# A change to a kernel

A Trainium2 kernel in Tile. Each change is traced through the code before it is run; then its result is given, and at the end why.

## The inputs

From the reference program:

~~~python
D_MODEL = 2048
BATCH = 1
SEQ = 256
DEPTH = 1
ATT_HEADS = 8
ATT_KV_HEADS = 2
HEAD_DIM = 128
IDX_HEADS = 8
IDX_DIM = 64
TOPK_MAX = 256
Q_BLOCK = 128
ROPE_THETA = 10000.0
ATT_SCALE = HEAD_DIM ** -0.5
IDX_SCALE = (IDX_HEADS * IDX_DIM) ** -0.5
HG_HEADS = 8
HG_KEY_DIM = 128
HG_VAL_DIM = 128
HG_CHUNK = 64
N_GROUPS = 4
EXPERTS_PER_GROUP = 8
N_EXPERTS = N_GROUPS * EXPERTS_PER_GROUP
EXPERT_FF = D_MODEL // 4
EPS = 1e-6
IN_SPLITS = (ATT_HEADS * HEAD_DIM, ATT_KV_HEADS * HEAD_DIM, ATT_KV_HEADS * HEAD_DIM,
             IDX_HEADS * IDX_DIM, IDX_DIM, IDX_HEADS,
             HG_HEADS * HG_KEY_DIM, HG_HEADS * HG_KEY_DIM, HG_HEADS * HG_VAL_DIM, HG_HEADS * HG_VAL_DIM,
             D_MODEL, D_MODEL)
IN_WIDTH = sum(IN_SPLITS)
kernel_name = 'hybrid_dsa_hgrn2_hmoe_block'
_first_inputs = setup_inputs
_narrow_inputs = setup_inputs
~~~

The reference program's inputs, by name, type and shape:

~~~text
x: float32 [1, 256, 2048]
c: float32 [1, 2048]
positions: int32 [1, 256]
w_ada: float32 [1, 2048, 12288]
b_ada: float32 [1, 12288]
g_norm1: float32 [1, 2048]
w_in: float32 [1, 2048, 10312]
g_head: float32 [1, 8, 128]
hg_lower_bounds: float32 [2, 1024]
w_attn_up: float32 [1, 1024, 2048]
w_hgrn_up: float32 [1, 1024, 2048]
w_out: float32 [1, 2048, 2048]
g_norm2: float32 [1, 2048]
w_router_group: float32 [1, 2048, 4]
b_router_group: float32 [1, 4]
w_router_expert: float32 [1, 2048, 32]
b_router_expert: float32 [1, 32]
w_exp_gate: float32 [1, 32, 2048, 512]
w_exp_up: float32 [1, 32, 2048, 512]
w_exp_down: float32 [1, 32, 512, 2048]
g_final: float32 [2048]
~~~

## The kernel

This version passes the check below. Parts that the changes do not touch are left out, as marked.

~~~python
from contextlib import ExitStack
import numpy as np
import concourse.bass as bass
from concourse import mybir
F32 = mybir.dt.float32
F32R = mybir.dt.float32r
I32 = mybir.dt.int32
AF = mybir.ActivationFunctionType
OP = mybir.AluOpType
AX = mybir.AxisListType
PSUM = bass.MemoryType.PSUM
D = 2048
S = 256
KT = D // 128
EPS = 1e-6
ATT_SCALE = 128 ** -0.5
IDX_SCALE = 512 ** -0.5
TOPK = 64
NEG = -1.0e30
LOWEST = -3.0e38
TAKEN = -3.3e38
C_HQ, C_HF, C_HI, C_HOG, C_GA, C_GH = 2120, 3144, 4168, 5192, 6216, 8264
N_EXP, CAP, FF = 32, 64, 512
R2 = 5
def _two_pi():
    parts, rest = [], 2 * np.pi
    for _ in range(2):
        m, e = np.frexp(rest)
        p = float(np.ldexp(np.floor(m * 4096), e - 12))
        parts.append(p)
        rest -= p
    return parts + [float(np.float32(rest))]
TWO_PI = _two_pi()
K_ID, K_IOTA, K_KEEP = 0, 128, 192
K_U, K_V, K_SU, K_NC, K_INV, K_CH, K_N = 192, 320, 448, 576, 704, 800, 802
# ... lines 36 to 38 left out
    same = (i[:, None] // 64) == (i[None, :] // 64)
# ... lines 40 to 44 left out
    for c0, dim in ((K_INV, 128), (K_INV + 64, 64)):
# ... lines 46 to 50 left out
class Block:
    def __init__(self, nc, tc, a, tap=None):
        self.nc, self.tc, self.a = nc, tc, a
        self.tap = tap or (lambda name, ap: None)
        with ExitStack() as ctx:
            self.ctx = ctx
            self.cst = ctx.enter_context(tc.tile_pool(name="cst", bufs=1))
            self.big = ctx.enter_context(tc.tile_pool(name="big", bufs=1))
            self.psum = ctx.enter_context(tc.tile_pool(name="ps", bufs=1, space=PSUM))
            self.n = 0
            self.sec = "a"
            with tc.tile_pool(name="dense", bufs=1, reuse_waits="tile") as self.dn:
# ... lines 63 to 69 left out
            with tc.tile_pool(name="moe", bufs=1, reuse_waits="tile") as self.moe:
                self.experts()
    def name(self, s):
        self.n += 1
        return f"{self.sec}_{s}{self.n}"
    def t8(self, shape, dt=F32):
        return self.big.tile(shape, dt, name=self.name("t8"), tag="t8", bufs=8)
    def t2(self, shape, dt=F32, tag="t2"):
        return self.dn.tile(shape, dt, name=self.name("t2"), tag=tag, bufs=25)
    def t1(self, shape, dt=F32):
        return self.dn.tile(shape, dt, name=self.name("t1"), tag="t1", bufs=6)
    def sm(self, shape, dt=F32):
        n = int(np.prod(shape[1:]))
        return self.dn.tile(shape, dt, name=self.name("sm"), tag="sm" if n <= 32 else "smm", bufs=48 if n <= 32 else 4)
    def keep(self, shape, dt=F32):
        return self.cst.tile(shape, dt, name=self.name("c"))
    def keepd(self, shape, dt=F32):
        return self.dn.tile(shape, dt, name=self.name("d"))
    def step(self, n=1):
        sec = self.sec
        for _ in range(n):
            while self.side:
                try:
                    next(self.side[0])
                    break
                except StopIteration:
                    self.side.pop(0)
        self.sec = sec
    def acc(self):
        return self.psum.tile([128, 512], F32, name=self.name("acc"), tag="acc", bufs=4)
    def misc(self):
        return self.psum.tile([128, 512], F32, name=self.name("ps"), tag="misc", bufs=3)
    def adabank(self):
        return self.psum.tile([128, 512], F32, name=self.name("ada"), tag="ada", bufs=1)
    def unit(self, src, shape):
        t = self.big.tile(shape, F32, name=self.name("u"), tag="ring", bufs=4)
        self.nc.sync.dma_start(t, src)
        return t
    def rsqrt(self, v, n):
        nc = self.nc
        sh = self.sm([128, 32], I32)
        nc.vector.tensor_scalar(sh[:, :n], v.bitcast(I32), 1, None, op0=OP.logical_shift_right)
        yi = self.sm([128, 32], I32)
        nc.vector.tensor_scalar(yi[:, :n], sh[:, :n], -1.0, float(0x5F3759DF), op0=OP.mult, op1=OP.add)
        y = yi.bitcast(F32)[:, :n]
        t = self.sm([128, 32])
        for _ in range(3):
            nc.vector.tensor_mul(t[:, :n], y, y)
            nc.vector.tensor_mul(t[:, :n], t[:, :n], v)
            nc.vector.tensor_scalar(t[:, :n], t[:, :n], -0.5, 1.5, op0=OP.mult, op1=OP.add)
            nc.vector.tensor_mul(y, y, t[:, :n])
        return y
    def mean_eps(self, ss, n):
        v = self.sm([128, 32])
        self.nc.vector.tensor_scalar(v[:, :ss.shape[-1]], ss, 1.0 / n, EPS, op0=OP.mult, op1=OP.add)
        return v[:, :ss.shape[-1]]
    def split_psum(self, ps, hi, lo, scale=1.0):
        nc = self.nc
        nc.scalar.activation(hi, ps, AF.Copy, scale=scale)
        if scale == 1.0:
            nc.vector.tensor_sub(lo, ps, hi.bitcast(F32))
        else:
            nc.vector.scalar_tensor_tensor(lo, ps, scale, hi.bitcast(F32), op0=OP.mult, op1=OP.subtract)
    def split_w(self, raw, n):
        nc = self.nc
        hi = self.dn.tile([128, 2, n], F32R, name=self.name("wr"), tag="wr", bufs=3)
        lo = self.dn.tile([128, 2, n], F32R, name=self.name("wl"), tag="wl", bufs=3)
        nc.scalar.activation(hi, raw, AF.Copy)
        nc.vector.tensor_sub(lo, raw, hi.bitcast(F32))
        return hi, lo
    def product(self, src, nk, c0, n, left, ps):
        nc = self.nc
        v = src.rearrange("(j p) c -> p j c", p=128)
        for u in range(nk // 4):
            raw = self.unit(v[:, 4 * u:4 * u + 4, c0:c0 + n], [128, 4, n])
            for q in range(2):
                hi, lo = self.split_w(raw[:, 2 * q:2 * q + 2, :], n)
                for jj in range(2):
                    j = 4 * u + 2 * q + jj
                    for t in range(2):
                        lr, ll = left(j, t)
                        self.three(ps[t][:, :n], lr, ll, hi[:, jj, :], lo[:, jj, :], j == 0, j == nk - 1)
            self.next_ada()
            self.step()
    def three(self, out, lr, ll, hi, lo, start, stop):
        mm = self.nc.tensor.matmul
        mm(out, lr, hi, start=start, stop=False)
        mm(out, lr, lo, start=False, stop=False)
        mm(out, ll, hi, start=False, stop=stop)
    def prepare(self):
# ... lines 160 to 164 left out
        crow = self.dn.tile([16, 128], F32, name="crow")
        nc.sync.dma_start(crow, a["c"].rearrange("o (r f) -> (o r) f", f=128))
        nc.sync.dma_start(k, a["consts"][:, 0:K_KEEP])
        rows = self.dn.tile([128, 128], F32, name="rows")
# ... lines 169 to 177 left out
        grow = self.dn.tile([16, 128], F32, name="grow")
        q.dma_start(grow, a["g_final"].rearrange("(r f) -> r f", f=128))
        self.k = k
        self.ident = k[:, K_ID:K_ID + 128]
        self.U, self.V, self.SU, self.NC = [kd[:, i - K_KEEP:i - K_KEEP + 128] for i in (K_U, K_V, K_SU, K_NC)]
# ... lines 183 to 190 left out
        ps = self.misc()
# ... lines 192 to 198 left out
        self.mod = {n: self.keep([128, 16]) for n in ("sc2", "sh2", "gt1", "gt2")}
# ... lines 200 to 205 left out
        ps = self.misc()
# ... lines 207 to 230 left out
        ps = self.misc()
        nc.tensor.transpose(ps[:, :16], grow, self.ident[:16, :16])
        self.gfin = self.keep([128, 16])
# ... lines 234 to 239 left out
        mx = self.t1([8, 128])
# ... lines 241 to 249 left out
        ps = self.misc()
# ... lines 251 to 254 left out
    def ada_turn(self, ps):
        nc = self.nc
        part = self.t2([128, 512])
        nc.scalar.activation(part, ps, AF.Copy)
        tp = self.misc()
        for i in range(4):
            nc.tensor.transpose(tp[:, i * 128:(i + 1) * 128], part[:, i * 128:(i + 1) * 128], self.ident)
        return tp.rearrange("p (i c r) -> p i c r", i=4, c=4)
# ... lines 263 to 279 left out
    def first_columns(self):
# ... lines 281 to 286 left out
        self.zi = [self.dn.tile([128, 584], F32, name=self.name("zi"), tag="zi", bufs=2) for _ in range(2)]
# ... lines 288 to 305 left out
        for g in range(4):
            ps = bank[g]
            v = self.ada_turn(ps)[:, :, :, 0]
            G = self.sm([128, 4, 2])
# ... lines 310 to 352 left out
    def left_h(self, j, t):
        s = slice(t * 128, (t + 1) * 128)
        return self.hr[j // 8][:, j % 8, s], self.hl[j // 8][:, j % 8, s]
    def rope_tables(self):
# ... lines 357 to 359 left out
        for t in range(2):
# ... lines 361 to 379 left out
            self.sin.append(sin)
    def rope(self, z, heads, half, t, c0):
        nc = self.nc
        n = heads * 2 * half
# ... lines 384 to 395 left out
    def attention(self):
# ... lines 397 to 470 left out
        self.yaT = [self.t8([128, 8, 256], F32R) for _ in range(2)]
        for t in range(2):
            nk = 128 * (t + 1)
            for g in range(2):
# ... lines 475 to 481 left out
                P = []
                for i2 in range(2):
# ... lines 484 to 490 left out
                    L = self.t2([128, 2, 256])
# ... lines 492 to 518 left out
        self.tap("yaT", self.yaT[0].bitcast(F32))
    def dense_columns(self, c0):
        ps = [self.acc(), self.acc()]
        self.product(self.a["w_in"][0], KT, c0, 512, self.left_h, ps)
        return ps
    def gate2(self, dst, ps, tmp):
        self.nc.scalar.activation(tmp, ps, AF.Tanh, scale=0.5)
        self.nc.vector.scalar_tensor_tensor(dst, tmp, 1.0, ps, op0=OP.add, op1=OP.mult)
    def middle_columns(self):
        self.sec = "hcol"
        nc, a = self.nc, self.a
        self.og = [[None] * 2 for _ in range(2)]
        self.f = [[None] * 2 for _ in range(2)]
        self.v = [[None] * 2 for _ in range(2)]
        for hh in range(2):
            AB = []
# ... lines 535 to 540 left out
            A, B = AB
# ... lines 542 to 571 left out
    def heads(self, x):
        return x.rearrange("p (h d) -> p h d", d=128)
    def hgrn(self):
# ... lines 575 to 583 left out
        self.yhT = [self.t8([128, 8, 256], F32R) for _ in range(2)]
        state = [None, None]
        late = []
        for hh in range(2):
            for t in range(2):
# ... lines 589 to 611 left out
                T = []
# ... lines 613 to 663 left out
        for t, hh, on, r in late:
# ... lines 665 to 677 left out
    def spread(self, col, ps):
        nc = self.nc
        dg = self.t2([128, 512])
        for i in range(4):
            nc.vector.tensor_scalar(dg[:, i * 128:(i + 1) * 128], self.ident, col[:, i:i + 1], None, op0=OP.mult)
        nc.tensor.matmul(ps, self.ones, dg, start=True, stop=True)
    def gates(self):
        self.sec = "gate"
        self.sig = [[None] * 8 for _ in range(2)]
        for c in range(8):
            ps = self.dense_columns(C_GA + 512 * c)
            for t in range(2):
                g = self.t2([128, 512])
                self.nc.scalar.activation(g, ps[t], AF.Tanh, scale=0.5)
                self.sig[t][c] = g
    def left_of(self, pair):
        def left(j, t):
            s = slice(t * 128, (t + 1) * 128)
            return pair[0][:, j, s], pair[1][:, j, s]
        return left
    def left_m(self, j, t):
        s = slice(t * 128, (t + 1) * 128)
        return self.mT[j // 8][0][:, j % 8, s], self.mT[j // 8][1][:, j % 8, s]
    def merge(self):
        self.sec = "up"
        nc, a = self.nc, self.a
        self.sec = "up"
        self.mT = [[self.t8([128, 8, 256], F32R) for _ in range(2)] for _ in range(2)]
        for c in range(4):
            pa = [self.acc(), self.acc()]
            self.product(a["w_attn_up"][0], 8, 512 * c, 512, self.left_of(self.yaT), pa)
            ph = [self.acc(), self.acc()]
            self.product(a["w_hgrn_up"][0], 8, 512 * c, 512, self.left_of(self.yhT), ph)
            for t in range(2):
                m, m2 = self.sig[t][c], self.sig[t][4 + c]
                nc.vector.scalar_tensor_tensor(m, m, 1.0, pa[t], op0=OP.add, op1=OP.mult)
                nc.vector.scalar_tensor_tensor(m2, m2, 1.0, ph[t], op0=OP.add, op1=OP.mult)
                nc.vector.tensor_add(m, m, m2)
                ps = self.misc()
                for i in range(4):
                    nc.tensor.transpose(ps[:, i * 128:(i + 1) * 128], m[:, i * 128:(i + 1) * 128], self.ident)
                s = slice(t * 128, (t + 1) * 128)
                g, j = c // 2, 4 * (c % 2)
                self.split_psum(self.heads(ps), self.mT[g][0][:, j:j + 4, s], self.mT[g][1][:, j:j + 4, s], scale=0.5)
    def router_weights(self):
        nc, a = self.nc, self.a
        q = nc.gpsimd
        wr = self.keepd([128, KT, 36])
        q.dma_start(wr[:, :, 0:4], a["w_router_group"][0].rearrange("(j p) e -> p j e", p=128))
        q.dma_start(wr[:, :, 4:36], a["w_router_expert"][0].rearrange("(j p) e -> p j e", p=128))
        br = self.keepd([128, 36])
        q.dma_start(br[:, 0:4], a["b_router_group"].to_broadcast([128, 4]))
        q.dma_start(br[:, 4:36], a["b_router_expert"].to_broadcast([128, 32]))
        self.wr, self.br = wr, br
    def router_bias(self):
        nc = self.nc
        sh2, G2 = self.mod["sh2"], self.mod["sc2"]
        nc.vector.tensor_mul(G2, G2, self.cols[:, 112:128])
        tr = self.sm([128, 36])
        nc.vector.tensor_scalar(tr, self.wr[:, 0, :], sh2[:, 0:1], None, op0=OP.mult)
        for j in range(1, KT):
            nc.vector.scalar_tensor_tensor(tr, self.wr[:, j, :], sh2[:, j:j + 1], tr, op0=OP.mult, op1=OP.add)
        ps = self.misc()
        nc.tensor.matmul(ps[:, 0:36], self.ones, tr, start=True, stop=True)
        nc.vector.tensor_add(self.br, self.br, ps[:, 0:36])
        nc.vector.tensor_mul(self.wr, self.wr, G2[:, :, None].to_broadcast([128, KT, 36]))
    def project(self):
# ... lines 745 to 747 left out
        self.x2 = [self.t8([128, D]) for _ in range(2)]
        ss = [self.sm([128, 4]) for _ in range(2)]
        rt = self.misc()
        for c in range(4):
            s = slice(512 * c, 512 * c + 512)
            gp = self.misc()
            self.spread(self.mod["gt1"][:, 4 * c:4 * c + 4], gp)
            gt = self.t2([128, 512])
            nc.scalar.activation(gt, gp, AF.Copy)
            ps = [self.acc(), self.acc()]
            self.product(a["w_out"][0], KT, 512 * c, 512, self.left_m, ps)
            for t in range(2):
                x = self.t2([128, 512])
                nc.gpsimd.dma_start(x, a["x"][0, t * 128:(t + 1) * 128, s])
                x2 = self.x2[t][:, s]
                nc.vector.tensor_mul(x2, ps[t], gt)
                nc.vector.tensor_add(x2, x2, x)
                scr = self.t2([128, 512])
                nc.scalar.activation(scr, x2, AF.Square, accum_out=ss[t][:, c:c + 1])
                tp = self.misc()
                for i in range(4):
                    nc.tensor.transpose(tp[:, i * 128:(i + 1) * 128], x2[:, i * 128:(i + 1) * 128], self.ident)
                xT = self.t2([128, 512])
                nc.vector.tensor_copy(xT, tp)
                for i in range(4):
                    nc.tensor.matmul(rt[:, 64 * t:64 * t + 36], xT[:, i * 128:(i + 1) * 128], self.wr[:, 4 * c + i, :],
                                     start=c == 0 and i == 0 and t == 0, stop=c == 3 and i == 3, skip_group_check=True)
        rstd = self.keep([128, 2])
        v = self.sm([128, 2])
        for t in range(2):
            nc.vector.tensor_reduce(v[:, t:t + 1], ss[t], axis=AX.X, op=OP.add)
        r = self.rsqrt(self.mean_eps(v, D), 2)
        nc.vector.tensor_copy(rstd, r)
        self.rstd = rstd
        self.route(rt)
    def route(self, rt):
        self.sec = "route"
        nc = self.nc
        T = lambda *s: self.sm([128, 2] + list(s))
        B = lambda x, *s: x.to_broadcast([128, 2] + list(s))
        V = nc.vector
        down = self.k[:, K_IOTA:K_IOTA + 8]
        lg = T(36)
        for t in range(2):
            V.scalar_tensor_tensor(lg[:, t, :], rt[:, 64 * t:64 * t + 36], self.rstd[:, t:t + 1], self.br, op0=OP.mult, op1=OP.add)
        self.tap("lg", lg)
        def first(values, n):
            mx = T(1)
            V.tensor_reduce(mx, values, axis=AX.X, op=OP.max)
            eq = T(n)
            V.tensor_tensor(eq, values, B(mx, n), op=OP.is_equal)
            w = T(n)
            V.tensor_scalar(w, down[:, None, 0:n].to_broadcast([128, 2, n]), -1.0, float(n), op0=OP.mult, op1=OP.add)
            V.tensor_mul(w, w, eq)
            m = T(1)
            V.tensor_reduce(m, w, axis=AX.X, op=OP.max)
            V.tensor_tensor(eq, w, B(m, n), op=OP.is_equal)
            return mx, eq
        g = lg[:, :, 0:4]
        gmax, og = first(g, 4)
        eg = T(4)
        V.tensor_sub(eg, g, B(gmax, 4))
        nc.scalar.activation(eg, eg, AF.Exp)
        pg = T(1)
        V.tensor_reduce(pg, eg, axis=AX.X, op=OP.add)
        e8 = T(8)
        tmp = T(8)
        for i in range(4):
            o = B(og[:, :, i:i + 1], 8)
            if i == 0:
                V.tensor_mul(e8, lg[:, :, 4:12], o)
            else:
                V.tensor_mul(tmp, lg[:, :, 4 + 8 * i:12 + 8 * i], o)
                V.tensor_add(e8, e8, tmp)
        m1, o1 = first(e8, 8)
        V.scalar_tensor_tensor(e8, o1, LOWEST, e8, op0=OP.mult, op1=OP.add)
        m2, o2 = first(e8, 8)
        ex = T(1)
        V.tensor_sub(ex, m2, m1)
        nc.scalar.activation(ex, ex, AF.Exp)
        den = T(1)
        V.tensor_scalar(den, ex, 1.0, None, op0=OP.add)
        V.tensor_mul(den, den, pg)
        V.reciprocal(den, den)
        w8 = T(8)
        V.tensor_mul(w8, o2, B(ex, 8))
        V.tensor_add(w8, w8, o1)
        V.tensor_mul(w8, w8, B(den, 8))
        V.tensor_add(o1, o1, o2)
        self.comb = self.keep([128, 2, 32])
        sel = self.keepd([128, 2, 32])
        for i in range(4):
            o = B(og[:, :, i:i + 1], 8)
            V.tensor_mul(sel[:, :, 8 * i:8 * i + 8], o1, o)
            V.tensor_mul(self.comb[:, :, 8 * i:8 * i + 8], w8, o)
        pos = self.misc()
        su = self.SU
        nc.tensor.matmul(pos[:, 0:32], su, sel[:, 0, :], start=True, stop=True)
        nc.tensor.matmul(pos[:, 32:64], su, sel[:, 1, :], start=False, stop=False, skip_group_check=True)
        nc.tensor.matmul(pos[:, 32:64], self.ones, sel[:, 0, :], start=False, stop=True, skip_group_check=True)
        self.pos = self.keep([128, 2, 32])
        V.scalar_tensor_tensor(self.pos, pos[:, 0:64].rearrange("p (t e) -> p t e", t=2), 1.0, sel, op0=OP.add, op1=OP.mult)
        V.tensor_scalar(self.pos, self.pos, -1.0, None, op0=OP.add)
        self.over = self.keep([128, 2, 32])
# ... lines 852 to 855 left out
        ps = self.misc()
        nc.tensor.matmul(ps[:, 0:1], self.ones, cnt, start=True, stop=True)
        self.flag = self.keep([128, 1], I32)
        V.tensor_copy(self.flag, ps[:, 0:1])
        self.tap("pos", self.pos)
        self.tap("comb", self.comb)
        for t in range(2):
            self.tap(f"x2{t}", self.x2[t])
    def slot(self, src, shape):
        tag, pool = self.ring_order[self.ring_i % len(self.ring_order)]
        self.ring_i += 1
        bufs = {"ring": 4, "t8": 8, "ring2": R2}[tag]
        t = pool.tile(shape, F32, name=self.name("u"), tag=tag, bufs=bufs)
        self.nc.sync.dma_start(t, src)
        return t
    def mt(self, shape, tag, bufs):
        return self.moe.tile(shape, F32, name=self.name(tag), tag=tag, bufs=bufs)
    def experts(self):
        self.sec = "moe"
        nc, a = self.nc, self.a
        V = nc.vector
        mm = nc.tensor.matmul
        self.ring_i = 0
        self.ring_order = [("ring", self.big)] * 4 + [("t8", self.big)] * 4 + [("ring2", self.moe)] * R2
        self.y = [self.t8([128, D]) for _ in range(2)]
        iota = self.k[:, K_IOTA:K_IOTA + CAP]
        wg = a["w_exp_gate"][0].rearrange("e (j p) f -> e p j f", p=128)
        wu = a["w_exp_up"][0].rearrange("e (j p) f -> e p j f", p=128)
        wd = a["w_exp_down"][0].rearrange("e (j p) d -> e p j d", p=128)
        for g4 in range(N_EXP // 4):
            P = []
            for t in range(2):
                p = self.mt([128, 4, CAP], "P", 4)
                for i in range(4):
                    e = 4 * g4 + i
                    V.tensor_scalar(p[:, i, :], iota, self.pos[:, t, e:e + 1], self.rstd[:, t:t + 1], op0=OP.is_equal, op1=OP.mult)
                P.append(p.rearrange("p e s -> p (e s)"))
            xg = self.gather(P)
            for pr in range(2):
                e0 = 4 * g4 + 2 * pr
                last = e0 == N_EXP - 2
                ps = self.misc()
                for t in range(2):
                    p = self.mt([128, 2, CAP], "Pc", 4)
                    for i in range(2):
                        V.tensor_scalar(p[:, i, :], iota, self.pos[:, t, e0 + i:e0 + i + 1], self.comb[:, t, e0 + i:e0 + i + 1],
                                        op0=OP.is_equal, op1=OP.mult)
                    nc.tensor.transpose(ps[:, t * 128:(t + 1) * 128], p.rearrange("p e s -> p (e s)"), self.ident)
                sc = self.mt([128, 256], "S", 3)
                V.tensor_copy(sc, ps[:, 0:256])
                gT = []
                for i in range(2):
                    e = e0 + i
                    sl = slice((2 * pr + i) * CAP, (2 * pr + i + 1) * CAP)
                    gu = self.acc()
                    for u in range(4):
                        wgu = [self.slot(w[e, :, 4 * u:4 * u + 4, :], [128, 4, FF]) for w in (wg, wu)]
                        for jj in range(4):
                            j = 4 * u + jj
                            for k in range(2):
                                mm(gu[64 * k:64 * k + 64, :], xg[j][:, sl], wgu[k][:, jj, :], start=j == 0, stop=j == KT - 1,
                                   skip_group_check=True)
                    gs = self.mt([128, FF], "gu", 2)
                    V.tensor_copy(gs, gu)
                    ps = self.misc()
                    for f in range(4):
                        nc.tensor.transpose(ps[:, f * 128:(f + 1) * 128], gs[:, f * 128:(f + 1) * 128], self.ident)
                    v = ps.rearrange("p (f s) -> p f s", f=4)
                    si = self.mt([128, 4, CAP], "si", 2)
                    nc.scalar.activation(si, v[:, :, 0:CAP], AF.Silu)
                    h = self.mt([128, 4, CAP], "hT", 4)
                    V.tensor_mul(h, si, v[:, :, CAP:2 * CAP])
                    gT.append(h)
                for c in range(4):
                    s = slice(512 * c, 512 * c + 512)
                    wdd = [self.slot(wd[e0 + i, :, :, s], [128, 4, 512]) for i in range(2)]
                    yp = self.acc()
                    for f in range(4):
                        for i in range(2):
                            mm(yp[64 * i:64 * i + 64, :], gT[i][:, f, :], wdd[i][:, f, :], start=f == 0, stop=f == 3,
                               skip_group_check=True)
                    ys = self.mt([128, 512], "ys", 3)
                    nc.scalar.activation(ys, yp, AF.Copy)
                    for t in range(2):
                        ps = self.misc()
                        mm(ps, sc[:, t * 128:(t + 1) * 128], ys, start=True, stop=True)
                        if e0 == 0:
                            V.tensor_copy(self.y[t][:, s], ps)
                        else:
                            V.tensor_add(self.y[t][:, s], self.y[t][:, s], ps)
        self.overflow(wg, wu, wd)
        for t in range(2):
            self.tap(f"y{t}", self.y[t])
        self.finish()
    def overflow(self, wg, wu, wd):
        nc, tc = self.nc, self.tc
        V = nc.vector
        mm = nc.tensor.matmul
        n = nc.values_load(self.flag[0:1, 0:1], min_val=0, max_val=2 * S)
        with tc.If(n > 0):
            P = []
            for t in range(2):
                p = self.mt([128, 2, 128], "P", 4)
                V.memset(p, 0.0)
                V.tensor_scalar(p[:, t, :], self.ident, self.rstd[:, t:t + 1], None, op0=OP.mult)
                P.append(p.rearrange("p e s -> p (e s)"))
            xg = self.gather(P)
            with tc.For_i(0, N_EXP, 1) as e:
                pg = [self.acc(), self.acc()]
                pu = [self.acc(), self.acc()]
                one = bass.ds(e, 1)
                for u in range(4):
                    wgu = [self.slot(w[one, :, 4 * u:4 * u + 4, :].rearrange("o p j f -> p (o j) f"), [128, 4, FF]) for w in (wg, wu)]
                    for jj in range(4):
                        j = 4 * u + jj
                        for t in range(2):
                            for k, ps in ((0, pg), (1, pu)):
                                mm(ps[t], xg[j][:, t * 128:(t + 1) * 128], wgu[k][:, jj, :], start=j == 0, stop=j == KT - 1)
                hT = []
                for t in range(2):
                    h = self.mt([128, FF], "ys", 3)
                    nc.scalar.activation(h, pg[t], AF.Silu)
                    V.tensor_mul(h, h, pu[t])
                    ps = self.misc()
                    for f in range(4):
                        nc.tensor.transpose(ps[:, f * 128:(f + 1) * 128], h[:, f * 128:(f + 1) * 128], self.ident)
                    x = self.mt([128, FF], "gu", 2)
                    V.tensor_copy(x, ps)
                    hT.append(x)
                for c in range(4):
                    s = slice(512 * c, 512 * c + 512)
                    w = self.slot(wd[one, :, :, s].rearrange("o p j d -> p (o j) d"), [128, 4, 512])
                    for t in range(2):
                        ps = self.misc()
                        for f in range(4):
                            mm(ps, hT[t][:, f * 128:(f + 1) * 128], w[:, f, :], start=f == 0, stop=f == 3)
                        y = self.y[t][:, s]
                        V.scalar_tensor_tensor(y, ps, self.over[:, t, one], y, op0=OP.mult, op1=OP.add)
    def gather(self, P):
        nc = self.nc
        xg = []
        for j in range(KT):
            ps = self.misc()
            for t in range(2):
                nc.tensor.matmul(ps[:, 0:256], self.x2[t][:, j * 128:(j + 1) * 128], P[t], start=t == 0, stop=t == 1)
            x = self.mt([128, 256], "xg", 22)
            nc.scalar.activation(x, ps[:, 0:256], AF.Identity, scale=self.mod["sc2"][:, j:j + 1], bias=self.mod["sh2"][:, j:j + 1])
            xg.append(x)
        return xg
    def rows_of(self, col):
        dg = self.mt([128, 512], "ys", 3)
        for i in range(4):
            self.nc.vector.tensor_scalar(dg[:, i * 128:(i + 1) * 128], self.ident, col[:, i:i + 1], None, op0=OP.mult)
        ps = self.acc()
        self.nc.tensor.matmul(ps, self.ones, dg, start=True, stop=True)
        return ps
    def finish(self):
        self.sec = "fin"
        nc, a = self.nc, self.a
        V = nc.vector
        ss = [self.mt([128, 4], "ss", 2) for _ in range(2)]
        for c in range(4):
            s = slice(512 * c, 512 * c + 512)
            gp = self.rows_of(self.mod["gt2"][:, 4 * c:4 * c + 4])
            for t in range(2):
                y = self.y[t][:, s]
                V.tensor_mul(y, y, gp)
                V.tensor_add(y, y, self.x2[t][:, s])
                scr = self.mt([128, 512], "ys", 3)
                nc.scalar.activation(scr, y, AF.Square, accum_out=ss[t][:, c:c + 1])
        v = self.mt([128, 2], "s2", 2)
        for t in range(2):
            V.tensor_reduce(v[:, t:t + 1], ss[t], axis=AX.X, op=OP.add)
        self.sm = lambda shape, dt=F32: self.moe.tile(shape, dt, name=self.name("sm"), tag="sm", bufs=8)
        r = self.rsqrt(self.mean_eps(v, D), 2)
        for c in range(4):
            s = slice(512 * c, 512 * c + 512)
            gp = self.rows_of(self.gfin[:, 4 * c:4 * c + 4])
            for t in range(2):
                y = self.y[t][:, s]
                V.scalar_tensor_tensor(y, y, r[:, t:t + 1], gp, op0=OP.mult, op1=OP.mult)
                nc.scalar.dma_start(a["out"][0, t * 128:(t + 1) * 128, s], y)
def body(nc, tc, a, tap=None):
    Block(nc, tc, a, tap)
_INS = ["x", "c", "positions", "w_ada", "b_ada", "g_norm1", "w_in", "g_head", "hg_lower_bounds", "w_attn_up", "w_hgrn_up",
        "w_out", "g_norm2", "w_router_group", "b_router_group", "w_router_expert", "b_router_expert",
        "w_exp_gate", "w_exp_up", "w_exp_down", "g_final"]
def kernel(**inputs):
# ... lines 1044 to 1049 left out
    a = {n: nc.dram_tensor(n, v.shape, mybir.dt.from_np(v.dtype), kind="ExternalInput").ap() for n, v in arrays.items()}
    a["out"] = nc.dram_tensor("out", (1, S, D), F32, kind="ExternalOutput").ap()
# ... lines 1052 to 1056 left out
~~~

## The check

Each version is built for the chip and then run in the instruction-level simulator with its race detector on. The run must end, and the outputs must be finite and agree with the reference within bounds. A version can fail by a data race, a semaphore race, a deadlock, NaN or inf, wrong values, a read of memory that it has not written, or a refusal by the build. The simulator fills memory that was never written with NaN and refuses most reads of bytes that still belong to an earlier tile. Tile gives a tile its slot at its first write; tiles of one tag take their slots in the order in which the code first writes them, while other ready work may be reordered; a deadlock over slots is found when the kernel is built. The race detector takes semaphore waits and drains, with what follows from them, as order. Queue order serves between TensorE's matmuls and transposes, except in the row-tile case below; on another engine it does not order a compute instruction's write after an earlier compute instruction's read, whatever the distance. It also counts as data races, when nothing orders them, two engines on one PSUM bank and 32-partition quadrant, reads included; two matmuls from different row tiles of one tiling mode into one bank and quadrant; and two Pool instructions in which different Q7 cores both read or both write the same 16 partitions, the cores being counted from each operand's start partition. A wait on an engine's compute instruction covers its earlier compute instructions. Most reads of SBUF or PSUM bytes last written under another tensor's name are refused, padding included.

## Change 1, to the kernel above

~~~diff
--- before.py
+++ after.py
@@ -21,7 +21,7 @@
 TAKEN = -3.3e38
 C_HQ, C_HF, C_HI, C_HOG, C_GA, C_GH = 2120, 3144, 4168, 5192, 6216, 8264
 N_EXP, CAP, FF = 32, 64, 512
-R2 = 5
+R2 = 6
 def _two_pi():
     parts, rest = [], 2 * np.pi
     for _ in range(2):
@@ -80,7 +80,7 @@
         return self.dn.tile(shape, dt, name=self.name("t1"), tag="t1", bufs=6)
     def sm(self, shape, dt=F32):
         n = int(np.prod(shape[1:]))
-        return self.dn.tile(shape, dt, name=self.name("sm"), tag="sm" if n <= 32 else "smm", bufs=48 if n <= 32 else 4)
+        return self.dn.tile(shape, dt, name=self.name("sm"), tag="sm" if n <= 32 else "smm", bufs=40 if n <= 32 else 8)
     def keep(self, shape, dt=F32):
         return self.cst.tile(shape, dt, name=self.name("c"))
     def keepd(self, shape, dt=F32):
@@ -114,8 +114,13 @@
         y = yi.bitcast(F32)[:, :n]
         t = self.sm([128, 32])
         for _ in range(3):
-            nc.vector.tensor_mul(t[:, :n], y, y)
-            nc.vector.tensor_mul(t[:, :n], t[:, :n], v)
+            if n <= 2:
+                for i in range(n):
+                    nc.vector.scalar_tensor_tensor(t[:, i:i + 1], y[:, i:i + 1], v[:, i:i + 1], y[:, i:i + 1],
+                                                   op0=OP.mult, op1=OP.mult)
+            else:
+                nc.vector.tensor_mul(t[:, :n], y, y)
+                nc.vector.tensor_mul(t[:, :n], t[:, :n], v)
             nc.vector.tensor_scalar(t[:, :n], t[:, :n], -0.5, 1.5, op0=OP.mult, op1=OP.add)
             nc.vector.tensor_mul(y, y, t[:, :n])
         return y
@@ -704,15 +709,15 @@
         self.sec = "up"
         self.mT = [[self.t8([128, 8, 256], F32R) for _ in range(2)] for _ in range(2)]
         for c in range(4):
-            pa = [self.acc(), self.acc()]
-            self.product(a["w_attn_up"][0], 8, 512 * c, 512, self.left_of(self.yaT), pa)
-            ph = [self.acc(), self.acc()]
-            self.product(a["w_hgrn_up"][0], 8, 512 * c, 512, self.left_of(self.yhT), ph)
-            for t in range(2):
-                m, m2 = self.sig[t][c], self.sig[t][4 + c]
-                nc.vector.scalar_tensor_tensor(m, m, 1.0, pa[t], op0=OP.add, op1=OP.mult)
-                nc.vector.scalar_tensor_tensor(m2, m2, 1.0, ph[t], op0=OP.add, op1=OP.mult)
-                nc.vector.tensor_add(m, m, m2)
+            for k, (w, left) in enumerate((("w_attn_up", self.yaT), ("w_hgrn_up", self.yhT))):
+                ps = [self.acc(), self.acc()]
+                self.product(a[w][0], 8, 512 * c, 512, self.left_of(left), ps)
+                for t in range(2):
+                    m = self.sig[t][4 * k + c]
+                    nc.vector.scalar_tensor_tensor(m, m, 1.0, ps[t], op0=OP.add, op1=OP.mult)
+            for t in range(2):
+                m = self.sig[t][c]
+                nc.vector.tensor_add(m, m, self.sig[t][4 + c])
                 ps = self.misc()
                 for i in range(4):
                     nc.tensor.transpose(ps[:, i * 128:(i + 1) * 128], m[:, i * 128:(i + 1) * 128], self.ident)
@@ -729,6 +734,8 @@
         q.dma_start(br[:, 0:4], a["b_router_group"].to_broadcast([128, 4]))
         q.dma_start(br[:, 4:36], a["b_router_expert"].to_broadcast([128, 32]))
         self.wr, self.br = wr, br
+        self.rev = self.keepd([128, 8])
+        nc.vector.tensor_scalar(self.rev, self.k[:, K_IOTA:K_IOTA + 8], -1.0, 8.0, op0=OP.mult, op1=OP.add)
     def router_bias(self):
         nc = self.nc
         sh2, G2 = self.mod["sh2"], self.mod["sc2"]
@@ -756,19 +763,24 @@
             nc.scalar.activation(gt, gp, AF.Copy)
             ps = [self.acc(), self.acc()]
             self.product(a["w_out"][0], KT, 512 * c, 512, self.left_m, ps)
+            x2 = []
             for t in range(2):
                 x = self.t2([128, 512])
                 nc.gpsimd.dma_start(x, a["x"][0, t * 128:(t + 1) * 128, s])
-                x2 = self.x2[t][:, s]
-                nc.vector.tensor_mul(x2, ps[t], gt)
-                nc.vector.tensor_add(x2, x2, x)
+                x2.append(self.x2[t][:, s])
+                nc.vector.tensor_mul(x2[t], ps[t], gt)
+                nc.vector.tensor_add(x2[t], x2[t], x)
                 scr = self.t2([128, 512])
-                nc.scalar.activation(scr, x2, AF.Square, accum_out=ss[t][:, c:c + 1])
+                nc.scalar.activation(scr, x2[t], AF.Square, accum_out=ss[t][:, c:c + 1])
+            for t in range(2):
                 tp = self.misc()
                 for i in range(4):
-                    nc.tensor.transpose(tp[:, i * 128:(i + 1) * 128], x2[:, i * 128:(i + 1) * 128], self.ident)
+                    nc.tensor.transpose(tp[:, i * 128:(i + 1) * 128], x2[t][:, i * 128:(i + 1) * 128], self.ident)
                 xT = self.t2([128, 512])
-                nc.vector.tensor_copy(xT, tp)
+                if t:
+                    nc.vector.tensor_copy(xT, tp)
+                else:
+                    nc.scalar.activation(xT, tp, AF.Copy)
                 for i in range(4):
                     nc.tensor.matmul(rt[:, 64 * t:64 * t + 36], xT[:, i * 128:(i + 1) * 128], self.wr[:, 4 * c + i, :],
                                      start=c == 0 and i == 0 and t == 0, stop=c == 3 and i == 3, skip_group_check=True)
@@ -783,63 +795,52 @@
     def route(self, rt):
         self.sec = "route"
         nc = self.nc
-        T = lambda *s: self.sm([128, 2] + list(s))
-        B = lambda x, *s: x.to_broadcast([128, 2] + list(s))
         V = nc.vector
-        down = self.k[:, K_IOTA:K_IOTA + 8]
-        lg = T(36)
-        for t in range(2):
-            V.scalar_tensor_tensor(lg[:, t, :], rt[:, 64 * t:64 * t + 36], self.rstd[:, t:t + 1], self.br, op0=OP.mult, op1=OP.add)
-        self.tap("lg", lg)
-        def first(values, n):
-            mx = T(1)
-            V.tensor_reduce(mx, values, axis=AX.X, op=OP.max)
-            eq = T(n)
-            V.tensor_tensor(eq, values, B(mx, n), op=OP.is_equal)
-            w = T(n)
-            V.tensor_scalar(w, down[:, None, 0:n].to_broadcast([128, 2, n]), -1.0, float(n), op0=OP.mult, op1=OP.add)
-            V.tensor_mul(w, w, eq)
-            m = T(1)
-            V.tensor_reduce(m, w, axis=AX.X, op=OP.max)
-            V.tensor_tensor(eq, w, B(m, n), op=OP.is_equal)
+        T = lambda n, m: self.sm([128, n, m])
+        g, e = T(2, 4), T(8, 8)
+        for t in range(2):
+            for out, c0, n in ((e[:, 4 * t:4 * t + 4, :].rearrange("p g e -> p (g e)"), 4, 32), (g[:, t, :], 0, 4)):
+                V.scalar_tensor_tensor(out, rt[:, 64 * t + c0:64 * t + c0 + n], self.rstd[:, t:t + 1], self.br[:, c0:c0 + n],
+                                       op0=OP.mult, op1=OP.add)
+        self.tap("g", g)
+        self.tap("e", e)
+        def first(v, r, n):
+            mx, eq, m = T(r, 1), T(r, n), T(r, 1)
+            V.tensor_reduce(mx, v, axis=AX.X, op=OP.max)
+            V.tensor_tensor(eq, v, mx.to_broadcast([128, r, n]), op=OP.is_equal)
+            V.tensor_mul(eq, eq, self.rev[:, None, 0:n].to_broadcast([128, r, n]))
+            V.tensor_reduce(m, eq, axis=AX.X, op=OP.max)
+            V.tensor_tensor(eq, eq, m.to_broadcast([128, r, n]), op=OP.is_equal)
             return mx, eq
-        g = lg[:, :, 0:4]
-        gmax, og = first(g, 4)
-        eg = T(4)
-        V.tensor_sub(eg, g, B(gmax, 4))
+        m1, o1 = first(e, 8, 8)
+        gmax, og = first(g, 2, 4)
+        e2 = T(8, 8)
+        V.scalar_tensor_tensor(e2, o1, LOWEST, e, op0=OP.mult, op1=OP.add)
+        eg = T(2, 4)
+        V.tensor_sub(eg, g, gmax.to_broadcast([128, 2, 4]))
         nc.scalar.activation(eg, eg, AF.Exp)
-        pg = T(1)
+        m2, o2 = first(e2, 8, 8)
+        pg = T(2, 1)
         V.tensor_reduce(pg, eg, axis=AX.X, op=OP.add)
-        e8 = T(8)
-        tmp = T(8)
-        for i in range(4):
-            o = B(og[:, :, i:i + 1], 8)
-            if i == 0:
-                V.tensor_mul(e8, lg[:, :, 4:12], o)
-            else:
-                V.tensor_mul(tmp, lg[:, :, 4 + 8 * i:12 + 8 * i], o)
-                V.tensor_add(e8, e8, tmp)
-        m1, o1 = first(e8, 8)
-        V.scalar_tensor_tensor(e8, o1, LOWEST, e8, op0=OP.mult, op1=OP.add)
-        m2, o2 = first(e8, 8)
-        ex = T(1)
+        sel = self.keepd([128, 2, 32])
+        self.comb = self.keep([128, 2, 32])
+        sel8 = sel.rearrange("p t (g e) -> p (t g) e", e=8)
+        comb8 = self.comb.rearrange("p t (g e) -> p (t g) e", e=8)
+        og1 = og.rearrange("p t g -> p (t g)")[:, :, None].to_broadcast([128, 8, 8])
+        V.tensor_add(sel8, o1, o2)
+        V.tensor_mul(sel8, sel8, og1)
+        ex = T(8, 1)
         V.tensor_sub(ex, m2, m1)
         nc.scalar.activation(ex, ex, AF.Exp)
-        den = T(1)
+        den = T(8, 1)
         V.tensor_scalar(den, ex, 1.0, None, op0=OP.add)
-        V.tensor_mul(den, den, pg)
+        d24 = den.rearrange("p (t g) o -> p t (g o)", t=2)
+        V.tensor_mul(d24, d24, pg.to_broadcast([128, 2, 4]))
         V.reciprocal(den, den)
-        w8 = T(8)
-        V.tensor_mul(w8, o2, B(ex, 8))
-        V.tensor_add(w8, w8, o1)
-        V.tensor_mul(w8, w8, B(den, 8))
-        V.tensor_add(o1, o1, o2)
-        self.comb = self.keep([128, 2, 32])
-        sel = self.keepd([128, 2, 32])
-        for i in range(4):
-            o = B(og[:, :, i:i + 1], 8)
-            V.tensor_mul(sel[:, :, 8 * i:8 * i + 8], o1, o)
-            V.tensor_mul(self.comb[:, :, 8 * i:8 * i + 8], w8, o)
+        V.tensor_mul(d24, d24, og)
+        V.tensor_mul(comb8, o2, ex.to_broadcast([128, 8, 8]))
+        V.tensor_add(comb8, comb8, o1)
+        V.tensor_mul(comb8, comb8, den.to_broadcast([128, 8, 8]))
         pos = self.misc()
         su = self.SU
         nc.tensor.matmul(pos[:, 0:32], su, sel[:, 0, :], start=True, stop=True)
@@ -861,11 +862,13 @@
         self.tap("comb", self.comb)
         for t in range(2):
             self.tap(f"x2{t}", self.x2[t])
-    def slot(self, src, shape):
+    def room(self, shape):
         tag, pool = self.ring_order[self.ring_i % len(self.ring_order)]
         self.ring_i += 1
         bufs = {"ring": 4, "t8": 8, "ring2": R2}[tag]
-        t = pool.tile(shape, F32, name=self.name("u"), tag=tag, bufs=bufs)
+        return pool.tile(shape, F32, name=self.name("u"), tag=tag, bufs=bufs)
+    def slot(self, src, shape):
+        t = self.room(shape)
         self.nc.sync.dma_start(t, src)
         return t
     def mt(self, shape, tag, bufs):
@@ -877,7 +880,11 @@
         mm = nc.tensor.matmul
         self.ring_i = 0
         self.ring_order = [("ring", self.big)] * 4 + [("t8", self.big)] * 4 + [("ring2", self.moe)] * R2
-        self.y = [self.t8([128, D]) for _ in range(2)]
+        self.z = [self.t8([128, D]) for _ in range(2)]
+        gt2 = self.moe.tile([128, D], F32, name="gt2")
+        for c in range(4):
+            ps = self.rows_of(self.mod["gt2"][:, 4 * c:4 * c + 4])
+            V.tensor_copy(gt2[:, 512 * c:512 * c + 512], ps)
         iota = self.k[:, K_IOTA:K_IOTA + CAP]
         wg = a["w_exp_gate"][0].rearrange("e (j p) f -> e p j f", p=128)
         wu = a["w_exp_up"][0].rearrange("e (j p) f -> e p j f", p=128)
@@ -890,19 +897,11 @@
                     e = 4 * g4 + i
                     V.tensor_scalar(p[:, i, :], iota, self.pos[:, t, e:e + 1], self.rstd[:, t:t + 1], op0=OP.is_equal, op1=OP.mult)
                 P.append(p.rearrange("p e s -> p (e s)"))
-            xg = self.gather(P)
+            xg = []
+            if g4:
+                self.gather(P, xg, KT)
             for pr in range(2):
                 e0 = 4 * g4 + 2 * pr
-                last = e0 == N_EXP - 2
-                ps = self.misc()
-                for t in range(2):
-                    p = self.mt([128, 2, CAP], "Pc", 4)
-                    for i in range(2):
-                        V.tensor_scalar(p[:, i, :], iota, self.pos[:, t, e0 + i:e0 + i + 1], self.comb[:, t, e0 + i:e0 + i + 1],
-                                        op0=OP.is_equal, op1=OP.mult)
-                    nc.tensor.transpose(ps[:, t * 128:(t + 1) * 128], p.rearrange("p e s -> p (e s)"), self.ident)
-                sc = self.mt([128, 256], "S", 3)
-                V.tensor_copy(sc, ps[:, 0:256])
                 gT = []
                 for i in range(2):
                     e = e0 + i
@@ -910,6 +909,7 @@
                     gu = self.acc()
                     for u in range(4):
                         wgu = [self.slot(w[e, :, 4 * u:4 * u + 4, :], [128, 4, FF]) for w in (wg, wu)]
+                        self.gather(P, xg, 4 * u + 4)
                         for jj in range(4):
                             j = 4 * u + jj
                             for k in range(2):
@@ -926,6 +926,17 @@
                     h = self.mt([128, 4, CAP], "hT", 4)
                     V.tensor_mul(h, si, v[:, :, CAP:2 * CAP])
                     gT.append(h)
+                ps = self.misc()
+                for t in range(2):
+                    p = self.mt([128, 2, CAP], "Pc", 4)
+                    for i in range(2):
+                        V.tensor_scalar(p[:, i, :], iota, self.pos[:, t, e0 + i:e0 + i + 1], self.comb[:, t, e0 + i:e0 + i + 1],
+                                        op0=OP.is_equal, op1=OP.mult)
+                    nc.tensor.transpose(ps[:, t * 128:(t + 1) * 128], p.rearrange("p e s -> p (e s)"), self.ident)
+                sc = self.mt([128, 256], "S", 2)
+                nc.scalar.activation(sc, ps[:, 0:256], AF.Copy)
+                if e0 == N_EXP - 2:
+                    self.prepare_finish()
                 for c in range(4):
                     s = slice(512 * c, 512 * c + 512)
                     wdd = [self.slot(wd[e0 + i, :, :, s], [128, 4, 512]) for i in range(2)]
@@ -934,20 +945,19 @@
                         for i in range(2):
                             mm(yp[64 * i:64 * i + 64, :], gT[i][:, f, :], wdd[i][:, f, :], start=f == 0, stop=f == 3,
                                skip_group_check=True)
-                    ys = self.mt([128, 512], "ys", 3)
-                    nc.scalar.activation(ys, yp, AF.Copy)
+                    ys = self.mt([128, 512], "ys", 4)
+                    V.tensor_mul(ys, yp, gt2[:, s])
                     for t in range(2):
                         ps = self.misc()
                         mm(ps, sc[:, t * 128:(t + 1) * 128], ys, start=True, stop=True)
-                        if e0 == 0:
-                            V.tensor_copy(self.y[t][:, s], ps)
-                        else:
-                            V.tensor_add(self.y[t][:, s], self.y[t][:, s], ps)
-        self.overflow(wg, wu, wd)
-        for t in range(2):
-            self.tap(f"y{t}", self.y[t])
+                        V.tensor_add(self.z[t][:, s], (self.x2 if e0 == 0 else self.z)[t][:, s], ps)
+                    if e0 == N_EXP - 2:
+                        self.scale_columns(c)
+        self.overflow(wg, wu, wd, gt2)
+        for t in range(2):
+            self.tap(f"z{t}", self.z[t])
         self.finish()
-    def overflow(self, wg, wu, wd):
+    def overflow(self, wg, wu, wd, gt2):
         nc, tc = self.nc, self.tc
         V = nc.vector
         mm = nc.tensor.matmul
@@ -959,7 +969,8 @@
                 V.memset(p, 0.0)
                 V.tensor_scalar(p[:, t, :], self.ident, self.rstd[:, t:t + 1], None, op0=OP.mult)
                 P.append(p.rearrange("p e s -> p (e s)"))
-            xg = self.gather(P)
+            room = [self.room([128, 8, 256]) for _ in range(2)]
+            xg = self.gather(P, [], KT, [room[j // 8][:, j % 8, :] for j in range(KT)])
             with tc.For_i(0, N_EXP, 1) as e:
                 pg = [self.acc(), self.acc()]
                 pu = [self.acc(), self.acc()]
@@ -973,7 +984,7 @@
                                 mm(ps[t], xg[j][:, t * 128:(t + 1) * 128], wgu[k][:, jj, :], start=j == 0, stop=j == KT - 1)
                 hT = []
                 for t in range(2):
-                    h = self.mt([128, FF], "ys", 3)
+                    h = self.mt([128, FF], "ys", 4)
                     nc.scalar.activation(h, pg[t], AF.Silu)
                     V.tensor_mul(h, h, pu[t])
                     ps = self.misc()
@@ -989,52 +1000,65 @@
                         ps = self.misc()
                         for f in range(4):
                             mm(ps, hT[t][:, f * 128:(f + 1) * 128], w[:, f, :], start=f == 0, stop=f == 3)
-                        y = self.y[t][:, s]
-                        V.scalar_tensor_tensor(y, ps, self.over[:, t, one], y, op0=OP.mult, op1=OP.add)
-    def gather(self, P):
-        nc = self.nc
-        xg = []
-        for j in range(KT):
+                        y = self.mt([128, 512], "ys", 4)
+                        V.tensor_mul(y, ps, gt2[:, s])
+                        z = self.z[t][:, s]
+                        V.scalar_tensor_tensor(z, y, self.over[:, t, one], z, op0=OP.mult, op1=OP.add)
+            for c in range(4):
+                self.scale_columns(c)
+    def gather(self, P, xg, upto, room=None):
+        nc = self.nc
+        while len(xg) < upto:
+            j = len(xg)
             ps = self.misc()
             for t in range(2):
                 nc.tensor.matmul(ps[:, 0:256], self.x2[t][:, j * 128:(j + 1) * 128], P[t], start=t == 0, stop=t == 1)
-            x = self.mt([128, 256], "xg", 22)
+            x = room[j] if room else self.mt([128, 256], "xg", 22)
             nc.scalar.activation(x, ps[:, 0:256], AF.Identity, scale=self.mod["sc2"][:, j:j + 1], bias=self.mod["sh2"][:, j:j + 1])
             xg.append(x)
         return xg
     def rows_of(self, col):
-        dg = self.mt([128, 512], "ys", 3)
+        dg = self.mt([128, 512], "ys", 4)
         for i in range(4):
             self.nc.vector.tensor_scalar(dg[:, i * 128:(i + 1) * 128], self.ident, col[:, i:i + 1], None, op0=OP.mult)
         ps = self.acc()
         self.nc.tensor.matmul(ps, self.ones, dg, start=True, stop=True)
         return ps
+    def prepare_finish(self):
+        nc = self.nc
+        self.zg = [self.t8([128, D]) for _ in range(2)]
+        self.ss = [self.mt([128, 4], "ss", 2) for _ in range(2)]
+        self.gf = []
+        for c in range(4):
+            ps = self.rows_of(self.gfin[:, 4 * c:4 * c + 4])
+            for i in range(2):
+                x = self.mt([128, 256], "xg", 22)
+                nc.scalar.activation(x, ps[:, 256 * i:256 * i + 256], AF.Copy)
+                self.gf.append(x)
+    def scale_columns(self, c):
+        nc = self.nc
+        for t in range(2):
+            z = self.z[t][:, 512 * c:512 * c + 512]
+            scr = self.mt([128, 512], "ys", 4)
+            nc.scalar.activation(scr, z, AF.Square, accum_out=self.ss[t][:, c:c + 1])
+            for i in range(2):
+                s = slice(512 * c + 256 * i, 512 * c + 256 * i + 256)
+                nc.vector.tensor_mul(self.zg[t][:, s], self.z[t][:, s], self.gf[2 * c + i])
     def finish(self):
         self.sec = "fin"
         nc, a = self.nc, self.a
         V = nc.vector
-        ss = [self.mt([128, 4], "ss", 2) for _ in range(2)]
-        for c in range(4):
-            s = slice(512 * c, 512 * c + 512)
-            gp = self.rows_of(self.mod["gt2"][:, 4 * c:4 * c + 4])
-            for t in range(2):
-                y = self.y[t][:, s]
-                V.tensor_mul(y, y, gp)
-                V.tensor_add(y, y, self.x2[t][:, s])
-                scr = self.mt([128, 512], "ys", 3)
-                nc.scalar.activation(scr, y, AF.Square, accum_out=ss[t][:, c:c + 1])
         v = self.mt([128, 2], "s2", 2)
         for t in range(2):
-            V.tensor_reduce(v[:, t:t + 1], ss[t], axis=AX.X, op=OP.add)
+            V.tensor_reduce(v[:, t:t + 1], self.ss[t], axis=AX.X, op=OP.add)
         self.sm = lambda shape, dt=F32: self.moe.tile(shape, dt, name=self.name("sm"), tag="sm", bufs=8)
         r = self.rsqrt(self.mean_eps(v, D), 2)
         for c in range(4):
             s = slice(512 * c, 512 * c + 512)
-            gp = self.rows_of(self.gfin[:, 4 * c:4 * c + 4])
-            for t in range(2):
-                y = self.y[t][:, s]
-                V.scalar_tensor_tensor(y, y, r[:, t:t + 1], gp, op0=OP.mult, op1=OP.mult)
-                nc.scalar.dma_start(a["out"][0, t * 128:(t + 1) * 128, s], y)
+            nc.scalar.activation(self.zg[0][:, s], self.zg[0][:, s], AF.Copy, scale=r[:, 0:1])
+            V.tensor_scalar(self.zg[1][:, s], self.zg[1][:, s], r[:, 1:2], None, op0=OP.mult)
+            for t in range(2):
+                nc.sync.dma_start(a["out"][0, t * 128:(t + 1) * 128, s], self.zg[t][:, s])
 def body(nc, tc, a, tap=None):
     Block(nc, tc, a, tap)
 _INS = ["x", "c", "positions", "w_ada", "b_ada", "g_norm1", "w_in", "g_head", "hg_lower_bounds", "w_attn_up", "w_hgrn_up",
~~~

### Trace

1. Hunks in order.
- `R2` 5 to 6: tag "ring2"; `ring_order` gets 14 entries.
- `sm`: "sm" 48 to 40, "smm" 4 to 8 slots.
- `rsqrt`: `scalar_tensor_tensor` per column for n ≤ 2.
- `merge`: each "acc" pair read right after its product.
- `router_weights`: new `self.rev` [128, 8].
- `project`: loop split; `xT` copy for t = 0 on ScalarE; tag "misc".
- `route`: rewritten on [128, 8, 8] tiles (tag "smm").
- `room`/`slot` split.
- `experts`: `z` for `y`, tile `gt2` [128, 2048], lazy gather, scatter matrix moved, "S" 3 to 2, "ys" 3 to 4, `prepare_finish`, `scale_columns`.
- `overflow`: `xg` in two `room` tiles, `gt2` product, `scale_columns` again.
- `gather`, `rows_of`, `finish`: `zg` (t8), `gf` ("xg"), `ss`; stores on sync.

2. `rsqrt`: (y·v)·y equals y·y·v; scalar `v[:, i:i + 1]` is an fp32 [128, 1] column. `t[:, :n]` is written column by column before the read. Equal values.

3. `merge`: k = 0 updates `sig[t][c]` from the attention product, k = 1 updates `sig[t][4 + c]`; the add follows. Each `scalar_tensor_tensor` has one PSUM input. Fewer "acc" tiles are live than before.

4. `project`: `rt` holds one of 3 "misc" slots; `gp` is released by the `gt` copy; `tp`(0) and `tp`(1) each need only their own copy. `tp`(0) is read by ScalarE only, so no second reader shares that bank. The order of `rt` matmuls is still c, t, i, with `start` on the first alone. No cycle, no collision.

5. `route`: `e` rows are (t g); `br[:, 4:36]` matches `rt[:, 64t+4 : 64t+36]`. "smm" tiles (64 elements): `e`, `o1`, `e2`, `o2`, four of 8. `rev` = 8 − iota; for n = 4 it is 8, 7, 6, 5, positive and falling, so the first maximum wins. It is written in `router_weights` from `self.k`; the call site is left out. `sel8` = (o1 + o2)·og; `den` = og / ((1 + ex)·pg), finite since 1 + ex ≥ 1 and pg ≥ 1; `comb8` = (o2·ex + o1)·den. `sel` and `comb` are written whole. "sm" tiles here number about 14 plus `rsqrt`'s; use in left-out parts is not printed.

6. Gather for g4 = 0: the call with `upto` 4, 8, 12, 16 fills `xg[4u..4u+3]` before the matmuls on j = 4u..4u+3; later calls find `len(xg)` = 16 and do nothing. For g4 ≥ 1 it is filled at once.

7. Values of `z`: the scatter matmul mixes rows, `gt2` scales columns and is equal on all partitions, so `ys = yp·gt2` commutes with it. e0 = 0 writes `z = x2 + ps`. The output is z·gf·r, as before.

8. "xg" slots in the last group: 16 `xg` + 8 `gf` = 24 against 22. `prepare_finish` comes after the gate/up matmuls of expert 31, the last reads of `xg`, and these need nothing from `gf`. The slots free up. `gf` stays live across the `If`, which is why `overflow` takes `room` tiles; "xg" is not allocated inside.

9. Ring position. Each pair takes 2·4·2 + 4·2 = 24 slots; 16 pairs take 384; 384 mod 14 = 6. Indices 0–3 are "ring", 4–7 "t8", 8–13 "ring2". So `room = [self.room([128, 8, 256]) for _ in range(2)]` gets indices 6 and 7, both "t8", 8192 bytes each, the size of the tag. With the old R2 = 5, 384 mod 13 = 7.

10. "t8" count before the `If`. `x2` (2), `z` (2) and, from `prepare_finish`, `zg` (2) are long-lived. In the last pair the `wdd` indices run 376..383, mod 14 = 12, 13, 0, 1, 2, 3, 4, 5; c = 3 takes two "t8". `zg` is first written in `scale_columns(0)`. At c = 3: 6 + 2 = 8 slots of 8. Earlier "t8" weights (indices 368..371) are released by gate/up matmuls. That fits exactly.

11. "t8" count inside the `If`. Can every new tile get a slot?
- `zg`, `z`: read in `finish` or in the `If` tail, live throughout the loop: 4.
- `room`: written by `gather`, read in every trip of `For_i`: 2.
- `x2`: last real read is the gather inside the `If`, before the loop. `self.tap` is an empty function by default, and the new `finish` no longer reads `x2`.
- Loop body: 8 `wgu` + 4 `w` = 12 slots, indices 386..397, mod 14 = 8, 9, 10, 11, 12, 13, 0, 1, 2, 3, 4, 5. So u = 0..2 take six "ring2", u = 3 takes two "ring", c = 0, 1 take two "ring", and `w` for c = 2, 3 take "t8".
During the gather: x2 2 + z 2 + zg 2 + room 2 = 8, full. The `w` tile of c = 2 is a ninth unless the slots of `x2` are free again.

12. Are they free? `x2` is allocated outside the `If` and last read inside it; its release depends on all its accessors, and an `If` is scheduled as one unit that does not interleave with work outside. If the release stands in the scope where `x2` was made, it follows the whole `If`, and `w`(c = 2) never gets a slot: `z` and `zg` are freed after `finish` or the `If`, `room` after the loop that needs `w`. If the release may stand inside the `If`, the count in the loop is 4 + 2 + 2 = 8 and it fits. The printed lines do not settle this. `x2` has accessors outside the `If` too, which speaks for the first reading. In the old version the count was x2 2 + y 2 + at most 4 ring entries = 8 with `x2` live to the end, so the old code never depended on this point.

13. Other tags in the `If`. "ring2": six tiles of six; "ring": four of four; the earlier holders are released before. "acc": `pg`, `pu` take 4, nothing outside is live. "ys": `h`, `y`, `scr` are short-lived. "ss" (2 of 2) is rewritten by `accum_out` per column. "P": two new of four.

14. Space in `moe`: +8192 (ring2) + 8192 (`gt2`) + 2048 ("ys") − 1024 ("S") = +17408 bytes per partition; `dense` gains four "smm" slots and loses eight "sm". The total cannot be formed from the printed lines; a refusal for space remains possible.

15. `finish`: ScalarE scales `zg[0]` with a [128, 1] scale under `Copy`, as `split_psum` uses an immediate; VectorE scales `zg[1]`; different tiles, and Tile places the waits before each store. All four column blocks of `zg` are written by `scale_columns(0..3)` in the last pair.

16. Weighing. Values and first writes close in steps 2–8 and 15. The main risk is step 11: "t8" is full with `x2`, `z`, `zg` and both `room` tiles, and the loop body asks for two more. It passes only if `x2` is released within the `If`. The author's own count of exactly 8 suggests reliance on that, so a pass is quite possible. The likelier outcome is a slot deadlock found at build; a space refusal ranks second.

Verdict before the run: it deadlocks (chance of passing: 40 in 100).

### Result

The version deadlocked.

~~~text
DeadlockException: Deadlock detected!
Tile moe_u2520_11015 (needed by I-10863, BassTileLoopBlock from kernel.py::974) is waiting for a slot of tag 't8' of pool 'big' (bufs=8); all of that tag's slots are held by moe_t81298_6501, moe_t81299_6502, moe_t82420_10612, moe_t82421_10613, moe_u2474_10797, moe_u2475_10798, out_t81131_5676, out_t81132_5677.
If the tiles on a line above must be live at the same time, raise bufs= for their tag or give some of them another tag.
  line 1076, in kernel: with tile.TileContext(nc) as tc:
~~~

## Trying a fix

Steps 11 and 12: moe_u2520 is `w` of c = 2, the ninth "t8" tile. Holders: z 1298/1299, zg 2420/2421, room 2474/2475, x2 1131/1132. The loop must stop drawing on "t8"; `room` and x2 may then stay.

~~~diff
--- before.py
+++ after.py
@@ -972,4 +972,5 @@
             room = [self.room([128, 8, 256]) for _ in range(2)]
             xg = self.gather(P, [], KT, [room[j // 8][:, j % 8, :] for j in range(KT)])
+            self.ring_order = [("ring", self.big)] * 4 + [("ring2", self.moe)] * R2
             with tc.For_i(0, N_EXP, 1) as e:
                 pg = [self.acc(), self.acc()]
~~~

`room` still takes indices 6 and 7, the last two of eight "t8" slots. The loop's 12 tiles then follow 386 mod 10 = 6: four "ring2", four "ring", four "ring2". The seventh and eighth "ring2" tiles reuse slots whose weights were read at u = 0, needing nothing later. No bytes are added. Reuse inside the loop block and a fault hidden behind the deadlock are the remaining risks. Chance of passing: 84 in 100.

The patched version passed the check.

The run confirms that the slots suffice once the loop's weights leave "t8". The patch cures the fault, on the simulator, not on a chip. It gives up two slots of the loop's rotation, ten entries against twelve tiles. "The loop must stop drawing on "t8"" is too strong: moving `room` to "ring" would leave "t8" two free slots. "x2 1131/1132" rests on left-out lines 745 to 747, where the section name is likely set.

## Why change 1 failed

The rule is the message's: tiles that hold a tag's slots, read again or not, cannot exceed `bufs`. A tile made outside the `If` and last read inside it still held its slots at the loop, likely because its release follows the `If`. The old kernel stayed within the tag: `x2`, `y` and three loop tiles, 7 of 8.

On a chip. The build stops while the instructions are being ordered, so no program exists and nothing reaches a chip.

The trace in hindsight. Steps 9 and 11 decided it. One count is loose: step 5 says "sm" tiles "number about 14", while the printed lines of `route` make 12, with lines 852 to 855 left out. Step 12 left open where `x2` is released and leaned to the first reading; the message, if its `out_t8` pair is `x2`, bears that reading out at the loop. Step 16's remark on the author's reliance was a guess. The space doubt of step 14, which rested on left-out lines, is settled: the patched version has the same pools and builds. Step 5 relied on the unprinted call of `router_weights`. Step 2's "Equal values" holds only up to fp32 rounding, because the order of the products changes.

To carry over. When a change alters the length of a round-robin over tags or adds long-lived tiles to one of them, recompute the position at each `If` or `For_i` and count the slots per tag. Count a tile written outside the block and last read inside it as held for the whole block.
